# Two-layer recurrent and retention token mixer with top-2 expert routing

A Trainium2 kernel in raw Bass, and a series of changes to it. Each change is traced through the code, then its result is given.

Each of two layers projects 768 tokens through streamed weights, runs a gated recurrence and a retention branch, merges both into `xT`, and then routes every token to two of 32 experts. SP issues weight loads, spills and stores, PE multiplies and transposes into PSUM, ACT and DVE evacuate and combine, and Pool builds and issues the indirect transfers. The expert stage works on blocks of 128 slots, two blocks to a trip of a register-bounded loop, with double buffers `XB`, `XT`, `WE` and `YB`. All engines share one large SBUF `arena`, and named semaphores with cumulative counts order every reuse. On ACT and DVE, `link` makes an instruction's completion visible to the next one on the same engine.

## The inputs

The reference program's inputs, by name, type and shape:

~~~text
x: float32 [1, 512, 1024]
c: float32 [1, 1024]
ctx: float32 [1, 256, 1024]
c_ctx: float32 [1024]
w_mod: float32 [2, 1024, 6144]
b_mod: float32 [2, 6144]
norm_mix_w: float32 [2, 1024]
norm_ffn_w: float32 [2, 1024]
w_in: float32 [2, 1024, 7680]
hgrn_lb_logits: float32 [2, 2, 512]
hgrn_norm_w: float32 [2, 512]
ret_decay_logit: float32 [2, 2, 4]
ret_gn_w: float32 [2, 1024]
w_o_hgrn: float32 [2, 512, 1024]
w_o_ret: float32 [2, 1024, 1024]
w_out: float32 [2, 1024, 1024]
router_group_w: float32 [2, 1024, 4]
router_group_b: float32 [2, 4]
router_expert_w: float32 [2, 1024, 32]
router_expert_b: float32 [2, 32]
expert_w_gate: float32 [2, 32, 1024, 256]
expert_w_up: float32 [2, 32, 1024, 256]
expert_w_down: float32 [2, 32, 256, 1024]
final_norm_w: float32 [1024]
~~~

## The kernel

This version passes the check below. Parts that the changes do not touch are left out, as marked.

~~~python
from contextlib import ExitStack
import concourse.bass as bass
from concourse import mybir
F32 = mybir.dt.float32
BF16 = mybir.dt.bfloat16
I32 = mybir.dt.int32
U32 = mybir.dt.uint32
ALU = mybir.AluOpType
ACT = mybir.ActivationFunctionType
AX = mybir.AxisListType
P = 128
D = 1024
KD = D // P
LAT, CTX = 512, 256
TOK = CTX + LAT
TT = TOK // P
DEPTH = 2
SEG = ((0, CTX, 1), (CTX, TOK, 0))
HEADS = 4
DV = 256
C = 64
LEVELS = 6
PART = 256
NPART = TOK // PART
UNITS = HEADS * 2 * NPART
EPS = 1e-6
F_MIN = 1e-30
QSCALE = float(P) ** -0.5
NG, NPG = 4, 8
NE = NG * NPG
DE = 256
BLK = 128
TOPK = 2
NBMAX = NE + TOPK * TOK // BLK
NBMAX += NBMAX % 2
CAP = NBMAX * BLK
XW = TOK + P
GROUPS = [("ff", 512, 0), ("fb", 1024, 0), ("q", 0, 0), ("v", 1536, 1), ("g", 2048, 0),
          ("rq", 2560, 0), ("rk", 3072, 0), ("rv0", 3584, 1), ("rv1", 4096, 1), ("rg0", 4608, 0), ("rg1", 5120, 0),
          ("ga0", 5632, 0), ("ga1", 6144, 0), ("gb0", 6656, 0), ("gb1", 7168, 0)]
NHG = 5
TILES = [(g, m) for g, (_, _, tm) in enumerate(GROUPS) for m in range(TT // 2 if tm else 4)]
TILES_HG = sum(1 for g, _ in TILES if g < NHG)
STEPS = len(TILES) - TILES_HG
SCR = {"rq": 0, "rk": 4, "rg0": 8, "rg1": 12, "ga0": 16, "ga1": 20, "gb0": 24, "gb1": 28}
UNIT_AT = {u * STEPS // UNITS: u for u in range(UNITS)}
NMOD = 6 * D // 512
USES = NMOD + len(GROUPS) + 4
V_BMOD, V_MIX, V_FFN, V_HGN, V_GN, V_FIN, V_RB, V_LB, V_N = 0, 48, 56, 64, 68, 76, 84, 85, 101
PER_LAYER = {}
for _n, _names in (
        (NMOD, "mod_mm mod_ev"), (len(TILES), "proj_mm proj_ev"), (KD, "y_mm y_ev out_mm sq_mix sq_ffn"),
        (16 * 12, "vec_ld"), (1, "final_vec idx0 plan slots vec_mm modT_mm ms_mix ms_ffn rstd_mix rstd_ffn lg_mm lgT Lg_mm rank_mm amod"),
        (16 * STEPS // 2, "spill0 spill1"), (16, "wohg mc_ld idx_clr idxs"), (HEADS, "hgate oT_mm hr"), (32, "rc_ld"),
        (HEADS * TT, "pv_mm rg_done on ro_ev roT_mm rvar rr"), (48 * HEADS // 2, "rqkv0 rqkv1"), (32 * KD // 2, "gab0 gab1"),
        (2 * KD, "x_mid h_mix h_ffn hm_mix hm_ffn"), (TT, "hstg hrow_mm yc_mm"), (16 * TT // 2, "hrow0 hrow1"),
        (32 * TT, "idx_sc"), (KD * TT, "x_end"), (UNITS, "ql kl f k k1 lnf dd ee"),
        (2 * UNITS, "sc_ev sc_mm kT kT_mm pS_mm scT o_mmh o_evh"), (13 * 2 * HEADS, "S"), (8 * HEADS, "rsc_ev rsc_mm"),
        (2 * HEADS, "rot_mm rot"), (2, "Mb gd gx"), (2 * TT, "yc"), (3, "pre pre_a"), (4 * HEADS, "dt"), (4 * TT, "m8"),
        (32 * TT // 2, "yg0 yg1")):
    for _name in _names.split():
        PER_LAYER[_name] = _n
def unit(u):
    h, r = divmod(u, 2 * NPART)
    d, n = divmod(r, NPART)
    part = n if d == 0 or n == 0 else NPART - n
    return h, d, n, part
def build(nc, a):
    with ExitStack() as ctx:
        def sb(name, shape, dt=F32):
            return ctx.enter_context(nc.sbuf_tensor(name, shape, dt))
        sems = {}
        def sem(name):
            if name not in sems:
                sems[name] = ctx.enter_context(nc.semaphore(name))
            return sems[name]
        def after(name, L, n):
            return sem(name), L * PER_LAYER.get(name, 0) + n
        xT = sb("xT", [P, KD, TOK])
        hT = sb("hT", [P, KD, TOK])
        ring = sb("ring", [P, 2, KD, 512])
        cst = sb("cst", [P, 2 * P + 2 * 7 * C])
        ident, meanw = cst[:, 0:P], cst[:, P:2 * P]
        masks = [cst[:, 2 * P + i * 7 * C:2 * P + (i + 1) * 7 * C].rearrange("p (l t) -> p l t", l=7) for i in range(2)]
        eps = sb("eps", [P, 1])
        ccrow = sb("ccrow", [16, P])
        cT = sb("cT", [P, 16])
        vrow = sb("vrow", [V_N, P])
        vec = sb("vec", [P, V_N])
        modT = sb("modT", [P, 48, 2])
        amod = sb("amod", [P, 2, KD, 2])
        lbm = sb("lbm", [P, 4, 8])
        dec = sb("dec", [P, 6, 8])
        wrt = sb("wrt", [P, KD, NG + NE])
        AR = 29000
        arena = sb("arena", [P, AR])
        def ar(off, n, **kw):
            assert off + n <= AR
            v = arena[:, off:off + n]
            return v.rearrange("p (a b) -> p a b", **kw) if kw else v
# ... lines 101 to 107 left out
        E = ar(15360, 8 * PART, a=8)
        QL = ar(17408, 7 * PART, a=7)
        KL = ar(19200, 7 * PART, a=7)
# ... lines 111 to 118 left out
        S = ar(22924, 3 * P, a=3)
        oacc = ar(23308, TT * P, a=TT)
        stage = [ar(24076, 1024), ar(25100, 1024)]
        junk = ar(26124, P)
        ss = ar(26252, 16)
# ... lines 124 to 127 left out
        PT = ar(6656, 3584)
# ... lines 129 to 132 left out
        XX, XP, XN = [rc[:, 1152 + i * XW:1152 + (i + 1) * XW] for i in range(3)]
# ... lines 134 to 140 left out
        WE = [ar(i * 6144, 6144) for i in range(2)]
        XB = [ar(12288 + i * 1024, 1024) for i in range(2)]
        XT = [ar(14336 + i * 1024, 1024, a=8) for i in range(2)]
        sg = [ar(16384 + i * 256, 256) for i in range(2)]
        hid = [ar(16896 + i * 256, 256) for i in range(2)]
        hidT = [ar(17408 + i * 256, 256, a=2) for i in range(2)]
        YB = [ar(17920 + i * 1024, 1024) for i in range(2)]
        mc = ar(20000, P + NBMAX * NE + NE + NBMAX)
        tri, jm = mc[:, 0:P], mc[:, P:P + NBMAX * NE].rearrange("p (j e) -> p j e", e=NE)
        io = mc[:, P + NBMAX * NE:P + NBMAX * NE + NE]
        lgT = ar(21700, TOK)
        Lg = ar(22470, TT * 36, a=TT)
        ro = ar(22700, 2300)
        hstg = [ar(25000, 1024), ar(26024, 1024)]
        nil = sb("nil", [P, 4])
        trib = sb("trib", [P, 2 * P], BF16)
        Mb = sb("Mb", [P, TT, NE], BF16)
        u8 = sb("u8", [P, 2 * TT, 8], U32)
        slots = sb("slots", [P, 4, TT], U32)
        tokid = sb("tokid", [P, TT], I32)
        idx0 = sb("idx0", [P, NBMAX], I32)
        idxs = sb("idxs", [P, NBMAX], I32)
        idxc = sb("idxc", [P, 2], I32)
        ebi = sb("ebi", [1, NBMAX + 2], I32)
        ps = ctx.enter_context(nc.psum_tensor("ps", [P, 8, 512], F32))
        def pair(b):
            return ps[:, b:b + 2, :].rearrange("p b n -> p (b n)")
        def tokens(b):
            return pair(b)[:, 256:1024]
        def dram(name, shape, dt=F32):
            return nc.dram_tensor(name, shape, dt, kind="Internal").ap()
        scr = dram("scr", (32, P, TOK))
        scrv = dram("scrv", (TOK, 1024))
        hrow = dram("hrow", (TOK, D))
        yrow = dram("yrow", (CAP, D))
        idxd = [dram(f"idxd{i}", (CAP, 1), I32) for i in range(DEPTH)]
        def uses(L):
            out = [a["w_mod"][L][:, g * 512:(g + 1) * 512] for g in range(NMOD)]
            out += [a["w_in"][L][:, c:c + 512] for _, c, _ in GROUPS]
            out += [a[n][L][:, c:c + 512] for n in ("w_o_ret", "w_out") for c in (0, 512)]
            return [x.rearrange("(k p) n -> p k n", p=P) for x in out]
        def used(L, n):
            if n < NMOD:
                return after("mod_mm", L, n + 1)
            n -= NMOD
            if n < len(GROUPS):
                return after("proj_mm", L, 1 + max(i for i, (g, _) in enumerate(TILES) if g == n))
            n -= len(GROUPS)
            return after("y_mm", L, 4 * (n + 1)) if n < 2 else after("out_mm", L, 4 * (n - 1))
        stream = [(L, n, x) for L in range(DEPTH) for n, x in enumerate(uses(L))]
        def ring_ready(eng, L, n):
            i = L * USES + n
            eng.wait_ge(sem(f"ring{i % 2}"), 16 * (i // 2 + 1))
        def reg_wait(eng, s, v, least=1):
            eng.wait_ge(s, v)
            if not isinstance(v, int):
                eng.wait_ge(s, least)
        def ret_transposes(pe, L, i):
            pe.wait_ge(*after("ro_ev", L, i + 1))
            if i >= 2:
                pe.wait_ge(*after("rg_done", L, i - 1))
            for e in range(2):
                mm = pe.transpose(ps[:, 6 + i % 2, e * P:(e + 1) * P], on[:, i % 2, e * P:(e + 1) * P], ident)
            mm.then_inc(sem("roT_mm"), 1)
        def head_gate(dve, L, h):
            dve.wait_ge(*after("oT_mm", L, h + 1))
            dve.scalar_tensor_tensor(out=hgate[:, h, :], in0=pair(6)[:, 0:TOK], scalar=vec[:, V_HGN + h:V_HGN + h + 1],
                                     in1=hgate[:, h, :], op0=ALU.mult, op1=ALU.mult).then_inc(sem("hgate"), 1)
        def ret_gate(dve, L, i):
            h, t = divmod(i, TT)
            dve.wait_ge(*after("roT_mm", L, i + 1))
            for e in range(2):
                x = rgate[:, 2 * h + e, t * P:(t + 1) * P]
                ins = dve.scalar_tensor_tensor(out=x, in0=ps[:, 6 + i % 2, e * P:(e + 1) * P], scalar=vec[:, V_GN + 2 * h + e:V_GN + 2 * h + e + 1],
                                               in1=x, op0=ALU.mult, op1=ALU.mult)
            ins.then_inc(sem("rg_done"), 1)
        block = ctx.enter_context(nc.Block())
        @block.sync
        def _(sp):
            def fill(i):
                if i >= len(stream):
                    return
                if i >= 2:
                    sp.wait_ge(*used(*stream[i - 2][:2]))
                sp.dma_start(ring[:, i % 2], stream[i][2]).then_inc(sem(f"ring{i % 2}"), 16)
# ... lines 226 to 232 left out
            for L in range(DEPTH):
# ... lines 234 to 251 left out
                for k, (g, m) in enumerate(TILES):
                    i = k - TILES_HG
                    if i >= 0:
                        sp.wait_ge(*after("proj_ev", L, k + 1))
                        name, _, tm = GROUPS[g]
                        if tm:
                            c0 = 512 if name == "rv1" else 0
                            dst = scrv[2 * m * P:(2 * m + 2) * P, c0:c0 + 512].rearrange("(b p) n -> p b n", p=P)
                            src = stage[i % 2].rearrange("p (b n) -> p b n", b=2)
                        else:
                            dst, src = scr[SCR[name] + m], stage[i % 2][:, 0:TOK]
                        sp.dma_start(dst, src).then_inc(sem(f"spill{i % 2}"), 16)
                    if k + 1 == len(TILES) or TILES[k + 1][0] != g:
                        fill(base + NMOD + g + 2)
                sp.wait_ge(*after("proj_mm", L, len(TILES)))
# ... lines 267 to 281 left out
                for m in range(KD):
                    if m >= 2:
                        sp.wait_ge(*after("y_ev", L, m - 1))
                    sp.dma_start(gab[m % 2][:, 0], scr[16 + m]).then_inc(sem(f"gab{m % 2}"), 16)
                    sp.dma_start(gab[m % 2][:, 1], scr[24 + m]).then_inc(sem(f"gab{m % 2}"), 16)
# ... lines 287 to 294 left out
                for t in range(TT):
                    sp.wait_ge(*after("hstg", L, t + 1))
                    sp.dma_start(hrow[t * P:(t + 1) * P, :], hstg[t % 2]).then_inc(sem(f"hrow{t % 2}"), 16)
                sp.wait_ge(*after("idx_sc", L, 16 * 2 * TT))
                sp.dma_start(idxs[:], idxd[L].rearrange("(p j) o -> p (j o)", p=P)).then_inc(sem("idxs"), 16)
                sp.wait_ge(*after("plan", L, 1))
                npairs = sp.value_load(ebi[0:1, NBMAX:NBMAX + 1], min_val=NE // 2, max_val=NBMAX // 2)
                last = sp.value_load(ebi[0:1, NBMAX + 1:NBMAX + 2], min_val=NE - 2, max_val=NBMAX - 2)
                def weights(i, b, which):
                    e = sp.value_load(ebi[0:1, bass.ds(2 * i + b, 1)], min_val=0, max_val=NE - 1)
                    w = WE[b]
                    if not isinstance(i, int):
                        sp.wait_ge(sem(f"d_mm{L}" if which else f"g_mm{L}"), 2 * i + b - 1)
                    if which == 0:
                        for n, o in (("expert_w_gate", 0), ("expert_w_up", 256)):
                            dst = w[:, 0:4096].rearrange("p (k n) -> p k n", k=8)[:, :, o:o + 256]
                            src = a[n][L].rearrange("e (p k) n -> e p k n", k=8)[bass.ds(e, 1)].rearrange("e p k n -> (e p) k n")
                            sp.dma_start(dst, src).then_inc(sem(f"wgu{b}_{L}"), 16)
                    else:
                        src = a["expert_w_down"][L].rearrange("e (p k) n -> e p (k n)", k=2)[bass.ds(e, 1)].rearrange("e p n -> (e p) n")
                        sp.dma_start(w[:, 4096:6144], src).then_inc(sem(f"wd{b}_{L}"), 16)
                def stores(i, b, j):
                    reg_wait(sp, sem(f"yev_a{L}"), 2 * i + b + 1)
                    reg_wait(sp, sem(f"yev_v{L}"), 2 * i + b + 1)
                    dst = yrow[bass.ds(j * BLK, BLK), :]
                    sp.dma_start(dst, YB[b]).then_inc(sem(f"yst{b}_{L}"), 16)
                for b in range(2):
                    weights(0, b, 0)
                    weights(0, b, 1)
                with sp.Fori(1, npairs) as i:
                    for b in range(2):
                        weights(i, b, 0)
                    for b in range(2):
                        weights(i, b, 1)
                        stores(i - 1, b, 2 * i + b - 2)
                for b in range(2):
                    sp.wait_ge(sem(f"yev_a{L}"), last + b + 1)
                    sp.wait_ge(sem(f"yev_v{L}"), last + b + 1)
                    sp.dma_start(yrow[bass.ds((last + b) * BLK, BLK), :], YB[b]).then_inc(sem(f"yst{b}_{L}"), 16)
            for t in range(LAT // P):
                sp.wait_ge(sem("o_ev"), t + 1)
                sp.dma_start(a["out"][0, t * P:(t + 1) * P, :], hstg[t % 2]).then_inc(sem(f"o_st{t % 2}"), 16)
            for i in range(2):
                sp.wait_ge(sem(f"o_st{i}"), 16 * (LAT // P // 2))
        @block.tensor
        def _(pe):
            def seg_mm(bank, lhsT, rhs, first, last):
                for s0, s1, _ in SEG:
                    b, c = (bank, 256) if s0 == 0 else (bank + 1, 0)
                    mm = pe.matmul(ps[0:lhsT.shape[1], b, c:c + s1 - s0], lhsT, rhs[:, s0:s1], start=first, stop=last)
                return mm
            def norm_sum(tag, L):
                for m in range(KD):
                    pe.wait_ge(*after(f"sq{tag}", L, m + 1))
                    mm = seg_mm(0, meanw, hT[:, m, :], m == 0, m == KD - 1)
                mm.then_inc(sem(f"ms{tag}"), 1)
# ... lines 351 to 360 left out
            for L in range(DEPTH):
# ... lines 362 to 381 left out
                def head_transposes(h):
                    pe.wait_ge(*after("on", L, TT * (h + 1)))
                    for t in range(TT):
                        mm = pe.transpose(pair(6)[:, t * P:(t + 1) * P], oacc[:, t, :], ident)
                    mm.then_inc(sem("oT_mm"), 1)
# ... lines 387 to 454 left out
                for h in range(HEADS):
# ... lines 456 to 459 left out
                    for i in range(2):
                        pe.matmul(ps[:, i, :], perm, qk[:, i, CTX:TOK], start=True, stop=True).then_inc(sem("rot_mm"), 1)
                    pe.wait_ge(*after("rot", L, 2 * (h + 1)))
                    for n, (s0, q0, q1) in enumerate(SCORES):
                        i = 8 * h + n
                        if n >= 4 or h:
                            pe.wait_ge(*after("rsc_ev", L, i - 3))
                        pe.matmul(ps[:, n % 4, 0:q1 - q0], qk[:, 1, s0:s0 + P], qk[:, 0, q0:q1],
# ... lines 468 to 487 left out
                for m in range(KD):
# ... lines 489 to 492 left out
                    if m >= 2:
                        pe.wait_ge(*after("y_ev", L, m - 1))
                    for k in range(4):
                        seg_mm(b, wohg[:, k, m * P:(m + 1) * P], hgate[:, k, :], k == 0, k == 3)
                    for k in range(KD):
                        mm = seg_mm(b + 2, r[:, k, (m % 4) * P:(m % 4 + 1) * P], rgate[:, k, :], k == 0, k == KD - 1)
                    mm.then_inc(sem("y_mm"), 1)
                pe.wait_ge(*after("y_ev", L, KD))
                for m in range(KD):
                    if m % 4 == 0:
# ... lines 503 to 530 left out
                                  start=t2 == 0, stop=t2 == t)
                for t in range(TT):
                    mm = pe.matmul(ps[:, 2, TT * NE:(TT + 1) * NE], trib[:, P:2 * P], Mb[:, t, :], start=t == 0, stop=t == TT - 1)
                mm.then_inc(sem("rank_mm"), 1)
                pe.wait_ge(*after("plan", L, 1))
                pe.wait_ge(*after("hstg", L, TT))
                npairs = pe.value_load(ebi[0:1, NBMAX:NBMAX + 1], min_val=NE // 2, max_val=NBMAX // 2)
                def blocks(i):
                    first = isinstance(i, int)
                    for b in range(2):
                        j = 2 * i + b
                        reg_wait(pe, sem(f"xg{b}_{L}"), 16 * i + 16, 16)
                        if not first or b:
                            reg_wait(pe, sem(f"xt_a{L}"), j)
                            reg_wait(pe, sem(f"xt_v{L}"), j)
                        for k in range(KD):
                            mm = pe.transpose(pair(0)[:, k * P:(k + 1) * P], XB[b][:, k:D:KD], ident)
                        mm.then_inc(sem(f"xt_mm{L}"), 1)
                    for b in range(2):
                        j = 2 * i + b
                        reg_wait(pe, sem(f"wgu{b}_{L}"), 32 * i + 32, 32)
                        reg_wait(pe, sem(f"xt_a{L}"), j + 1)
                        reg_wait(pe, sem(f"xt_v{L}"), j + 1)
                        for k in range(KD):
                            mm = pe.matmul(ps[:, 2 + b, :], XT[b][:, k, :], WE[b][:, k * 512:(k + 1) * 512], start=k == 0,
                                           stop=k == KD - 1)
                        mm.then_inc(sem(f"g_mm{L}"), 1)
                    for b in range(2):
                        j = 2 * i + b
                        reg_wait(pe, sem(f"hid{L}"), j + 1)
                        for k in range(2):
                            mm = pe.transpose(ps[:, 4, k * P:(k + 1) * P], hid[b][:, k:DE:2], ident)
                        mm.then_inc(sem(f"ht_mm{L}"), 1)
                        reg_wait(pe, sem(f"hidT{L}"), j + 1)
                        reg_wait(pe, sem(f"wd{b}_{L}"), 16 * i + 16, 16)
                        if not first or b:
                            reg_wait(pe, sem(f"yev_a{L}"), j)
                            reg_wait(pe, sem(f"yev_v{L}"), j)
                        for n in range(2):
                            for k in range(2):
                                mm = pe.matmul(ps[:, 5 + n, :], hidT[b][:, k, :],
                                               WE[b][:, 4096 + k * 1024 + n * 512:4096 + k * 1024 + (n + 1) * 512],
                                               start=k == 0, stop=k == 1)
                        mm.then_inc(sem(f"d_mm{L}"), 1)
                blocks(0)
                with pe.Fori(1, npairs) as i:
                    blocks(i)
                for t in range(TT):
# ... lines 579 to 595 left out
        def _(act):
            chain = [0]
            def link(ins):
                chain[0] += 1
                ins.then_inc(sem("act_chain"), 1)
                act.wait_ge(sem("act_chain"), chain[0])
            def norm_squares(tag, L):
                for m in range(KD):
                    act.activation(hT[:, m, :], xT[:, m, :], ACT.Square).then_inc(sem(f"sq{tag}"), 1)
            def norm_rstd(tag, L):
                act.wait_ge(*after(f"ms{tag}", L, 1))
                link(act.activation(rstd, tokens(0), ACT.Ln, bias=eps[:]))
                act.activation(rstd, rstd, ACT.Exp, scale=-0.5).then_inc(sem(f"rstd{tag}"), 1)
# ... lines 609 to 621 left out
            for L in range(DEPTH):
# ... lines 623 to 637 left out
                def unit_log(u):
                    act.wait_ge(*after("f", L, u + 1))
                    act.activation(gg[:, :, 1:C + 1], ff.rearrange("p (c t) -> p c t", t=C), ACT.Ln).then_inc(sem("lnf"), 1)
                def unit_exp(u):
                    act.wait_ge(*after("dd", L, u + 1))
                    act.activation(E, E, ACT.Exp).then_inc(sem("ee"), 1)
                def head_norm(h):
                    act.wait_ge(*after("o_evh", L, 12 * (h + 1)))
                    for t in range(TT):
                        link(act.activation(junk, oacc[:, t, :], ACT.Square, accum_out=ss[:, t:t + 1]))
                    link(act.activation(ss[:, 8:8 + TT], ss[:, 0:TT], ACT.Ln, scale=1.0 / P, bias=eps[:]))
                    act.activation(ss[:, 8:8 + TT], ss[:, 8:8 + TT], ACT.Exp, scale=-0.5).then_inc(sem("hr"), 1)
                for k, (g, m) in enumerate(TILES):
                    name, _, tm = GROUPS[g]
                    b = 2 * (k % 2)
                    st = k - TILES_HG
                    if st == 0:
                        if L == 0:
                            act.wait_ge(sem("yclr"), 16 * (NBMAX - NE))
                        unit_log(0)
                        unit_exp(0)
                    act.wait_ge(*after("proj_mm", L, k + 1))
                    src = tokens(b)
                    if name in ("ff", "fb"):
                        ins = act.activation(sig[name == "fb"][:, m, :], src, ACT.Sigmoid)
                    elif name == "q":
                        ins = act.activation(hq[:, m, :], src, ACT.Silu)
                    elif name == "g":
                        ins = act.activation(hgate[:, m, :], src, ACT.Silu)
                    elif name == "v":
                        ins = act.activation(hv[:, 2 * m:2 * m + 2, :], ps[:, b:b + 2, :], ACT.Copy)
                    else:
# ... lines 670 to 672 left out
                        if tm:
                            ins = act.activation(stage[st % 2], pair(b), fn)
                        else:
                            ins = act.activation(stage[st % 2][:, 0:TOK], src, fn, scale=QSCALE if name == "rq" else 1.0)
                    ins.then_inc(sem("proj_ev"), 1)
                    if st in UNIT_AT:
# ... lines 679 to 713 left out
                act.activation(ro[:, 32:32 + TT], ro[:, 32:32 + TT], ACT.Exp).then_inc(sem("gx"), 1)
                act.wait_ge(*after("plan", L, 1))
                npairs = act.value_load(ebi[0:1, NBMAX:NBMAX + 1], min_val=NE // 2, max_val=NBMAX // 2)
                def blocks(i):
                    first = isinstance(i, int)
                    for b in range(2):
                        j = 2 * i + b
                        if not first:
                            reg_wait(act, sem(f"g_mm{L}"), j - 1)
                        reg_wait(act, sem(f"xt_mm{L}"), j + 1)
                        act.activation(XT[b][:, 0:4, :], ps[:, 0, :].rearrange("p (k t) -> p k t", k=4), ACT.Copy).then_inc(sem(f"xt_a{L}"), 1)
                    for b in range(2):
                        j = 2 * i + b
                        if not first:
                            reg_wait(act, sem(f"hid{L}"), j - 1)
                        reg_wait(act, sem(f"g_mm{L}"), j + 1)
                        act.activation(sg[b], ps[:, 2 + b, 0:DE], ACT.Silu).then_inc(sem(f"sg{L}"), 1)
                    for b in range(2):
                        j = 2 * i + b
                        if not first:
                            reg_wait(act, sem(f"yst{b}_{L}"), 16 * i, 16)
                        reg_wait(act, sem(f"d_mm{L}"), j + 1)
                        act.activation(YB[b][:, 0:512], ps[:, 5, :], ACT.Copy).then_inc(sem(f"yev_a{L}"), 1)
                blocks(0)
                with act.Fori(1, npairs) as i:
                    blocks(i)
            act.wait_ge(*after("x_end", DEPTH - 1, KD * TT))
            norm_squares("_fin", 0)
            norm_rstd("_fin", 0)
            for t in range(LAT // P):
                act.wait_ge(sem("o_mm"), t + 1)
                if t >= 2:
# ... lines 746 to 748 left out
        def _(dve):
            chain = [0]
            def link(ins):
                chain[0] += 1
                ins.then_inc(sem("dve_chain"), 1)
                dve.wait_ge(sem("dve_chain"), chain[0])
            def norm_scale(tag, L, w):
                dve.wait_ge(*after(f"rstd{tag}", L, 1))
                for m in range(KD):
                    for s0, s1, s in SEG:
                        dve.scalar_tensor_tensor(out=hT[:, m, s0:s1], in0=xT[:, m, s0:s1], scalar=w(m, s),
                                                 in1=rstd[:, s0:s1], op0=ALU.mult, op1=ALU.mult).then_inc(sem(f"hm{tag}"), 1)
# ... lines 761 to 767 left out
            for L in range(DEPTH):
# ... lines 769 to 839 left out
                def queries(u):
                    h, d, n, part = unit(u)
                    dve.wait_ge(*after("ee", L, u + 1))
                    q = hq[:, h, part * PART:(part + 1) * PART].unsqueeze(1).to_broadcast([P, 7, PART])
                    dve.scalar_tensor_tensor(out=QL, in0=E[:, d:d + 7, :], scalar=QSCALE, in1=q, op0=ALU.mult,
                                             op1=ALU.mult).then_inc(sem("ql"), 1)
# ... lines 846 to 880 left out
                for k, (g, m) in enumerate(TILES):
                    st = k - TILES_HG
                    if st not in UNIT_AT:
                        continue
                    u = UNIT_AT[st]
# ... lines 886 to 892 left out
                    if u % 6 == 5:
                        dve.wait_ge(*after("hr", L, u // 6 + 1))
                        for t in range(TT):
                            dve.tensor_scalar(oacc[:, t, :], oacc[:, t, :], ss[:, 8 + t:9 + t], None, ALU.mult).then_inc(sem("on"), 1)
                head_gate(dve, L, HEADS - 1)
                for h in range(HEADS):
                    dve.wait_ge(*after(f"rqkv{h % 2}", L, 48 * (h // 2 + 1)))
                    dve.wait_ge(*after("rc_ld", L, 32))
                    for i in range(2):
                        x = rqk[h % 2][:, i, CTX:TOK]
                        dve.wait_ge(*after("rot_mm", L, 2 * h + i + 1))
                        if i or h or L:
                            dve.wait_ge(*after("rot", L, 2 * h + i))
                        link(dve.tensor_tensor(rtmp, ps[:, i, :], sinT, ALU.mult))
                        link(dve.tensor_tensor(x, x, cosT, ALU.mult))
                        dve.tensor_tensor(x, x, rtmp, ALU.add).then_inc(sem("rot"), 1)
                    dve.wait_ge(*after("rot", L, 2 * h + 2))
                    dve.wait_ge(*after("dt", L, 4 * (h + 1)))
                    link(dve.tensor_tensor(Wd, Wd, wtmp, ALU.mult))
                    link(dve.tensor_tensor(Wd[:, 384:512], Wd[:, 384:512], ident, ALU.add))
                    link(dve.tensor_tensor(Dc, Dc, dtmp, ALU.add))
                    def scores(n):
                        s0, q0, q1 = SCORES[n]
                        i = 8 * h + n
# ... lines 917 to 936 left out
                    for n in range(8):
                        scores(n)
                    for t in range(TT):
                        ret_norm(TT * h + t)
                        if TT * h + t:
                            ret_gate(dve, L, TT * h + t - 1)
                ret_gate(dve, L, HEADS * TT - 1)
                for m in range(KD):
                    b = 4 * (m % 2)
                    dve.wait_ge(*after("y_mm", L, m + 1))
                    dve.wait_ge(*after(f"gab{m % 2}", L, 32 * (m // 2 + 1)))
                    if m or L:
                        dve.wait_ge(*after("y_ev", L, m))
                    link(dve.tensor_tensor(ytmp, tokens(b), gab[m % 2][:, 0], ALU.mult))
                    link(dve.tensor_tensor(merged[:, m, :], tokens(b + 2), gab[m % 2][:, 1], ALU.mult))
                    dve.tensor_tensor(merged[:, m, :], merged[:, m, :], ytmp, ALU.add).then_inc(sem("y_ev"), 1)
                for m in range(KD):
                    dve.wait_ge(*after("out_mm", L, m + 1))
                    for s0, s1, s in SEG:
                        dve.scalar_tensor_tensor(out=xT[:, m, s0:s1], in0=tokens(2 * (m % 2))[:, s0:s1], scalar=modT[:, 16 + m, s:s + 1],
                                                 in1=xT[:, m, s0:s1], op0=ALU.mult, op1=ALU.add).then_inc(sem("x_mid"), 1)
                norm_scale("_ffn", L, lambda m, s: amod[:, 1, m, s:s + 1])
                dve.wait_ge(*after("mc_ld", L, 16))
                dve.wait_ge(*after("Lg_mm", L, 1))
                link(dve.tensor_copy(Lg, ps[:, 1, 0:TT * 36].rearrange("p (t e) -> p t e", e=36)))
                def r_(off, n, **kw):
                    v = ro[:, off:off + n]
                    return v.rearrange("p (a b) -> p a b", **kw) if kw else v
# ... lines 965 to 974 left out
                sl = r_(1410, 4 * TT, a=4)
                ebf = r_(1440, NBMAX + 2)
                link(dve.memset(pad, -3.0e38))
                link(dve.tensor_copy(pad[:, :, 0:NG], Lg[:, :, 0:NG]))
# ... lines 979 to 1022 left out
                for n in range(1, TT):
                    link(dve.tensor_scalar(bs, cnt, float(n * BLK), None, ALU.is_gt))
                    link(dve.tensor_tensor(nb, nb, bs, ALU.add))
                link(dve.tensor_tensor_scan(inc, one32, nb, 0.0, ALU.mult, ALU.add))
                link(dve.tensor_tensor(bs, inc, nb, ALU.subtract))
                for c0 in range(0, NBMAX, NBMAX // 2):
                    n2 = NBMAX // 2
                    jt = r_(1500, n2 * NE, a=n2)
                    link(dve.tensor_tensor(jt, jm[:, c0:c0 + n2, :], inc.unsqueeze(1).to_broadcast([P, n2, NE]), ALU.is_ge))
                    link(dve.tensor_reduce(ebf[:, c0:c0 + n2], jt, AX.X, ALU.add))
                link(dve.tensor_scalar(ebf[:, 0:NBMAX], ebf[:, 0:NBMAX], float(NE - 1), None, ALU.min))
                hb = mc[:, P + NBMAX * NE + NE:P + NBMAX * NE + NE + NBMAX]
                link(dve.tensor_tensor(hb, hb, inc[:, NE - 1:NE].to_broadcast([P, NBMAX]), ALU.is_lt))
                link(dve.tensor_reduce(ebf[:, NBMAX:NBMAX + 1], hb[:, 0:NBMAX:2], AX.X, ALU.add))
                link(dve.tensor_scalar(ebf[:, NBMAX + 1:NBMAX + 2], ebf[:, NBMAX:NBMAX + 1], 2.0, -2.0, ALU.mult, ALU.add))
                dve.tensor_copy(ebi[0:1, :], ebf[0:1, :]).then_inc(sem("plan"), 1)
                for i, O in enumerate((O1, O2)):
                    for dst, tab in ((rk, rank), (bb, bs.unsqueeze(1).to_broadcast([P, TT, NE]))):
                        t4 = tmp4.rearrange("p (a b) -> p a b", a=TT)
                        link(dve.tensor_tensor(t4, O, tab, ALU.mult))
                        link(dve.tensor_reduce(dst[:, i, :], t4, AX.X, ALU.add))
                link(dve.tensor_scalar(rj, rk, float(BLK), None, ALU.is_ge))
                for n in range(2, TT):
                    link(dve.tensor_scalar(t6, rk, float(n * BLK), None, ALU.is_ge))
                    link(dve.tensor_tensor(rj, rj, t6, ALU.add))
                link(dve.tensor_tensor(bb, bb, rj, ALU.add))
                link(dve.tensor_scalar(rj, rj, float(-BLK), None, ALU.mult))
                link(dve.tensor_tensor(rk, rk, rj, ALU.add))
                link(dve.tensor_scalar(t6, bb, float(BLK), None, ALU.mult))
                link(dve.tensor_tensor(sl[:, 0:2, :], t6, rk, ALU.add))
                link(dve.tensor_scalar(t6, rk, float(NBMAX), None, ALU.mult))
                link(dve.tensor_tensor(sl[:, 2:4, :], t6, bb, ALU.add))
                dve.tensor_copy(slots[:], sl).then_inc(sem("slots"), 1)
                npairs = dve.value_load(ebi[0:1, NBMAX:NBMAX + 1], min_val=NE // 2, max_val=NBMAX // 2)
                def blocks(i):
                    first = isinstance(i, int)
                    for b in range(2):
                        j = 2 * i + b
                        if not first:
                            reg_wait(dve, sem(f"g_mm{L}"), j - 1)
                        reg_wait(dve, sem(f"xt_mm{L}"), j + 1)
                        dve.tensor_copy(XT[b][:, 4:8, :], ps[:, 1, :].rearrange("p (k t) -> p k t", k=4)).then_inc(sem(f"xt_v{L}"), 1)
                    for b in range(2):
                        j = 2 * i + b
                        reg_wait(dve, sem(f"sg{L}"), j + 1)
                        if not first:
                            reg_wait(dve, sem(f"ht_mm{L}"), j - 1)
                        dve.tensor_tensor(hid[b], ps[:, 2 + b, DE:2 * DE], sg[b], ALU.mult).then_inc(sem(f"hid{L}"), 1)
                    for b in range(2):
                        j = 2 * i + b
                        reg_wait(dve, sem(f"ht_mm{L}"), j + 1)
                        dve.tensor_copy(hidT[b], ps[:, 4, 0:256].rearrange("p (k t) -> p k t", k=2)).then_inc(sem(f"hidT{L}"), 1)
                        if not first:
                            reg_wait(dve, sem(f"yst{b}_{L}"), 16 * i, 16)
                        reg_wait(dve, sem(f"d_mm{L}"), j + 1)
                        dve.tensor_copy(YB[b][:, 512:1024], ps[:, 6, :]).then_inc(sem(f"yev_v{L}"), 1)
                blocks(0)
                with dve.Fori(1, npairs) as i:
                    blocks(i)
                for t in range(TT):
                    s = 1 if t < CTX // P else 0
                    dve.wait_ge(*after(f"yg{t % 2}", L, 32 * (t // 2 + 1)))
                    if t >= 2:
                        dve.wait_ge(*after("yc_mm", L, t - 1))
                    y = WE[t % 2]
# ... lines 1088 to 1095 left out
                                                 in1=x, op0=ALU.mult, op1=ALU.add).then_inc(sem("x_end"), 1)
                dve.wait_ge(*after("x_end", L, KD * TT))
                dve.memset(gg[:, 0, 0:1], 0.0).then_inc(sem("final_vec"), 1)
                dve.wait_ge(*after("final_vec", L, 1))
            dve.wait_ge(sem("rstd_fin"), 1)
            for m in range(KD):
                for s0, s1, s in SEG:
                    dve.scalar_tensor_tensor(out=hT[:, m, s0:s1], in0=xT[:, m, s0:s1], scalar=vec[:, V_FIN + m:V_FIN + m + 1],
                                             in1=rstd[:, s0:s1], op0=ALU.mult, op1=ALU.mult).then_inc(sem("h_fin"), 1)
        @block.gpsimd
        def _(pool):
            def after_wait(s, v, c=1):
                pool.wait_ge(s, v)
                pool.tensor_tensor(nil[:, c:c + 1], nil[:, 0:1], nil[:, 0:1], ALU.add)
            pool.memset(nil[:], 0.0).then_inc(sem("clr"), 1)
            pool.memset(stage[0], 0.0).then_inc(sem("clr"), 1)
            pool.wait_ge(sem("clr"), 2)
            for j in range(NE, NBMAX):
                pool.dma_start(yrow[j * BLK:(j + 1) * BLK, :], stage[0]).then_inc(sem("yclr"), 16)
            pool.iota(tokid[:], pattern=[[P, TT]], base=0, channel_multiplier=1).then_inc(sem("tokid"), 1)
            for L in range(DEPTH):
                pool.memset(idx0[:], 0).then_inc(sem("idx0"), 1)
                for u in range(UNITS):
                    h, d, n, part = unit(u)
                    pool.wait_ge(*after("ee", L, u + 1))
                    pool.wait_ge(*after("k", L, u + 1))
                    if u:
                        pool.wait_ge(*after("o_mmh", L, 2 * u))
                    pool.tensor_tensor(KL, E[:, 1 - d:8 - d, :], kk.unsqueeze(1).to_broadcast([P, 7, PART]),
                                       ALU.mult).then_inc(sem("kl"), 1)
                pool.wait_ge(*after("slots", L, 1))
                pool.wait_ge(*after("idx_clr", L, 16))
                pool.wait_ge(sem("tokid"), 1)
                for t in range(TT):
                    for i in range(2):
                        pool.indirect_dma_start(
                            out=idxd[L], out_offset=bass.IndirectOffsetOnAxis(ap=slots[:, 2 + i, t:t + 1], axis=0),
                            in_=tokid[:, t:t + 1], in_offset=None).then_inc(sem("idx_sc"), 16)
                pool.wait_ge(*after("idxs", L, 16))
                for i in range(2):
                    pool.wait_ge(*after(f"hrow{i}", L, 16 * (TT // 2)))
                npairs = pool.value_load(ebi[0:1, NBMAX:NBMAX + 1], min_val=NE // 2, max_val=NBMAX // 2)
                def blocks(i):
                    for b in range(2):
                        j = 2 * i + b
                        if not isinstance(i, int):
                            reg_wait(pool, sem(f"xt_mm{L}"), j - 1)
                        pool.tensor_copy(idxc[:, b:b + 1], idxs[:, bass.ds(j, 1)]).then_inc(sem(f"idxc{L}"), 1)
                        after_wait(sem(f"idxc{L}"), j + 1)
                        pool.indirect_dma_start(
                            out=XB[b], out_offset=None, in_=hrow,
                            in_offset=bass.IndirectOffsetOnAxis(ap=idxc[:, b:b + 1].bitcast(U32), axis=0)).then_inc(sem(f"xg{b}_{L}"), 16)
                blocks(0)
                with pool.Fori(1, npairs) as i:
                    blocks(i)
                for b in range(2):
                    after_wait(sem(f"yst{b}_{L}"), 16 * npairs, 2 + b)
                for t in range(TT):
                    if t >= 2:
                        pool.wait_ge(*after("yc", L, 2 * (t - 1)))
                    for i in range(2):
                        pool.indirect_dma_start(
                            out=WE[t % 2][:, i * D:(i + 1) * D], out_offset=None, in_=yrow,
                            in_offset=bass.IndirectOffsetOnAxis(ap=slots[:, i, t:t + 1], axis=0)).then_inc(sem(f"yg{t % 2}"), 16)
def HEADS_S(u, n):
    scan, part = divmod(u, NPART)
    return 13 * scan + 1 + 4 * part + n
SCORES = [(s, CTX, TOK) for s in range(0, TOK, P)] + [(s, 0, CTX) for s in range(0, CTX, P)]
PT_AT = [sum(q1 - q0 for _, q0, q1 in SCORES[:n]) for n in range(len(SCORES))]
_INS = ["x", "c", "ctx", "c_ctx", "w_mod", "b_mod", "norm_mix_w", "norm_ffn_w", "w_in", "hgrn_lb_logits", "hgrn_norm_w",
        "ret_decay_logit", "ret_gn_w", "w_o_hgrn", "w_o_ret", "w_out", "router_group_w", "router_group_b",
        "router_expert_w", "router_expert_b", "expert_w_gate", "expert_w_up", "expert_w_down", "final_norm_w"]
def tables():
# ... lines 1169 to 1174 left out
    for d in range(2):
# ... lines 1176 to 1182 left out
        cst[:, 2 * P + d * 7 * C:2 * P + (d + 1) * 7 * C] = np.tile(m.reshape(C, -1), (2, 1))
# ... lines 1184 to 1197 left out
    rc[:, 1152 + 2 * XW:] = np.maximum(-xx, 0)
    mc = np.zeros((P, P + NBMAX * NE + NE + NBMAX), f)
    mc[:, 0:P] = np.triu(np.ones((P, P)), 1)
    mc[:, P:P + NBMAX * NE] = np.repeat(np.arange(NBMAX), NE)[None, :]
    mc[:, P + NBMAX * NE:P + NBMAX * NE + NE] = np.arange(NE)[None, :]
    mc[:, P + NBMAX * NE + NE:] = np.arange(NBMAX)[None, :]
    return {"cst": cst, "rc": rc, "mc": mc}
def kernel(**inputs):
# ... lines 1206 to 1213 left out
    for name, x in data.items():
        arrays[f"in_{name}"] = x
        aps[name] = nc.dram_tensor(f"in_{name}", x.shape, _mybir.dt.from_np(x.dtype), kind="ExternalInput").ap()
    aps["out"] = nc.dram_tensor("out_0", (1, LAT, D), _mybir.dt.float32, kind="ExternalOutput").ap()
# ... lines 1218 to 1221 left out
~~~

## The check

Each version is built for the chip and then run in the instruction-level simulator with its race detector on. The run must end, and the outputs must be finite and agree with the reference within bounds. A version can fail by a data race (a PSUM bank conflict among them), a semaphore race, a deadlock, NaN or inf, wrong values, a read of memory that it has not written, or a refusal by the build. The simulator fills memory that was never written with NaN and refuses most reads of bytes that still belong to an earlier tile.

## Change 1, to the kernel above

~~~diff
--- before.py
+++ after.py
@@ -1141,7 +1141,8 @@
                         if not isinstance(i, int):
                             reg_wait(pool, sem(f"xt_mm{L}"), j - 1)
                         pool.tensor_copy(idxc[:, b:b + 1], idxs[:, bass.ds(j, 1)]).then_inc(sem(f"idxc{L}"), 1)
-                        after_wait(sem(f"idxc{L}"), j + 1)
+                        pool.wait_ge(sem(f"idxc{L}"), j + 1)
+                        pool.wait_ge(*after("plan", L, 1))
                         pool.indirect_dma_start(
                             out=XB[b], out_offset=None, in_=hrow,
                             in_offset=bass.IndirectOffsetOnAxis(ap=idxc[:, b:b + 1].bitcast(U32), axis=0)).then_inc(sem(f"xg{b}_{L}"), 16)
@@ -1149,7 +1150,7 @@
                 with pool.Fori(1, npairs) as i:
                     blocks(i)
                 for b in range(2):
-                    after_wait(sem(f"yst{b}_{L}"), 16 * npairs, 2 + b)
+                    pool.wait_ge(sem(f"yst{b}_{L}"), 16 * npairs)
                 for t in range(TT):
                     if t >= 2:
                         pool.wait_ge(*after("yc", L, 2 * (t - 1)))
~~~

On Pool, the change replaces both `after_wait` calls by plain waits, so the additions into `nil` no longer follow them, and puts a wait on `plan` before each gather into `XB`. Two things are to be checked: whether each gather reads `idxc` only after the `tensor_copy` that fills it, and whether the gathers from `yrow` start only after every store counted in `yst{b}_{L}`.

`pool.tensor_copy(idxc[:, b:b + 1], ...)` increments `idxc{L}` by one, and the copies run j = 0, 1, 2 and on. The count reaches j + 1 only when copy j has completed, and `pool.wait_ge(sem(f"idxc{L}"), j + 1)` stands between that copy and its gather. The wait on `plan` asks for L + 1. DVE increments `plan` ahead of `slots`, and Pool has already waited for `slots`, so it holds nothing up. Copy j + 2 reuses the column only after `xt_mm{L}` >= j + 1, when PE has transposed the rows that gather j fetched. The first place holds; the removed additions touched only `nil`.

SP stores one block per `b` in each of trips 1 to npairs - 1 and one more per `b` behind its loop. That makes npairs stores of 16 increments, so 16 * npairs is the whole count of `yst{b}_{L}` and is reached only with every store landed. Both waits precede `for t in range(TT)` on Pool, so the second place holds too.

Verdict: it passes the check.

Result: the version passed the check.

## Change 2, to the kernel above

~~~diff
--- before.py
+++ after.py
@@ -1149,7 +1149,7 @@
                 with pool.Fori(1, npairs) as i:
                     blocks(i)
                 for b in range(2):
-                    after_wait(sem(f"yst{b}_{L}"), 16 * npairs, 2 + b)
+                    after_wait(sem(f"yst{b}_{L}"), 16 * npairs)
                 for t in range(TT):
                     if t >= 2:
                         pool.wait_ge(*after("yc", L, 2 * (t - 1)))
~~~

The change lets the two `after_wait` calls behind Pool's loop use the default column 1 of `nil` instead of columns 2 and 3. Two things are to be checked: whether successive Pool writes to `nil[:, 1:2]` are ordered against each other, and whether the gathers from `yrow` still start only after all stores counted in both `yst{b}_{L}` semaphores.

For block j Pool runs the copy into `idxc`, the addition into `nil[:, 1:2]`, and the gather. The addition has no `then_inc`. Inside the loop, addition j + 1 waits for `idxc{L}` >= j + 2; that increment comes from copy j + 1, which stands behind addition j, so each rewrite is covered. Behind the loop no further copy stands ahead of the two calls. The call for b = 0 waits on `yst0`, whose last store goes back through `yev`, PE and the last pair's gathers to the `idxc` count of the last copy. The addition behind that copy lies outside this chain. The write after `yst0` therefore meets the last loop addition on the same column, unordered. The call for b = 1 repeats the fault against the call before it, one instruction later.

The waits on `yst{b}_{L}` themselves are unchanged, 16 * npairs for each `b` ahead of the gathers, so the second place holds. By the Trainium skill's page "GPSIMD Engine Reference" each core serves its own 16 partitions in turn, and both writes store 0.0, so a chip takes no harm; the race check is what is violated.

Verdict: it fails with a data race.

Result: the version failed with a data race.

~~~text
RaceCondition: Single-core race (core 0)
WRITE(nil) without proper synchronization with prior op WRITE(nil) which is Pool instruction #152, but this WRITE is only synchronized with Pool instructions through #151.
Prior Instruction I-14354 :  PL TensorTensor wait:S[idxc0]>=R[Pool_tmp_14351] out=[dt.float32@nil_set+1:[[4, 128], [1, 1]]] in=[dt.float32@nil_set:[[4, 128], [1, 1]], dt.float32@nil_set:[[4, 128], [1, 1]]] op=AluOpType.add 
Current Instruction I-14363 :  PL TensorTensor wait:S[yst0_0]>=R[Pool_tmp_14360] out=[dt.float32@nil_set+1:[[4, 128], [1, 1]]] in=[dt.float32@nil_set:[[4, 128], [1, 1]], dt.float32@nil_set:[[4, 128], [1, 1]]] op=AluOpType.add 
~~~

## Change 3, to the kernel above

~~~diff
--- before.py
+++ after.py
@@ -152,7 +152,7 @@
         Lg = ar(22470, TT * 36, a=TT)
         ro = ar(22700, 2300)
         hstg = [ar(25000, 1024), ar(26024, 1024)]
-        nil = sb("nil", [P, 4])
+        nil = sb("nil", [P, 2])
         trib = sb("trib", [P, 2 * P], BF16)
         Mb = sb("Mb", [P, TT, NE], BF16)
         u8 = sb("u8", [P, 2 * TT, 8], U32)
@@ -1104,9 +1104,9 @@
                                              in1=rstd[:, s0:s1], op0=ALU.mult, op1=ALU.mult).then_inc(sem("h_fin"), 1)
         @block.gpsimd
         def _(pool):
-            def after_wait(s, v, c=1):
+            def after_wait(s, v):
                 pool.wait_ge(s, v)
-                pool.tensor_tensor(nil[:, c:c + 1], nil[:, 0:1], nil[:, 0:1], ALU.add)
+                pool.tensor_tensor(nil[:, 1:2], nil[:, 0:1], nil[:, 0:1], ALU.add)
             pool.memset(nil[:], 0.0).then_inc(sem("clr"), 1)
             pool.memset(stage[0], 0.0).then_inc(sem("clr"), 1)
             pool.wait_ge(sem("clr"), 2)
@@ -1149,7 +1149,7 @@
                 with pool.Fori(1, npairs) as i:
                     blocks(i)
                 for b in range(2):
-                    after_wait(sem(f"yst{b}_{L}"), 16 * npairs, 2 + b)
+                    after_wait(sem(f"yst{b}_{L}"), 16 * npairs)
                 for t in range(TT):
                     if t >= 2:
                         pool.wait_ge(*after("yc", L, 2 * (t - 1)))
~~~

The change narrows `nil` to two columns, removes the column argument of `after_wait`, and makes every call write column 1. Two things are to be checked: whether successive Pool writes to `nil[:, 1:2]`, above all the two behind the loop, are ordered against each other, and whether every remaining access to `nil` stays inside its two columns.

Every call of `after_wait` now adds into `nil[:, 1:2]`, and that addition increments no semaphore. Between two loop calls stands a `tensor_copy` that increments `idxc{L}`. Addition j + 1 waits for that copy's count, j + 2, and the copy stands behind addition j on Pool, so loop writes are ordered. After the last trip the order is copy 2 * npairs - 1, its addition, its gather, then the call for `yst0`. That wait leads back from SP's last store through `YB`, the down matmuls and the transposes of both blocks to the last gathers, which stand on the last copy's `idxc` count. It proves the copy finished, not the addition after it. The first write behind the loop thus lands on column 1 with the last loop write unsynchronized. The write for `yst1` has the same fault against the one for `yst0`, but comes later.

The remaining accesses are `nil[:]`, column 0 and column 1, so the two-column width is respected. The values are all 0.0 + 0.0, and each core handles its own partitions, so a chip would keep correct data; the detector's ordering rule is broken.

Verdict: it fails with a data race.

Result: the version failed with a data race.

~~~text
RaceCondition: Single-core race (core 0)
WRITE(nil) without proper synchronization with prior op WRITE(nil) which is Pool instruction #152, but this WRITE is only synchronized with Pool instructions through #151.
Prior Instruction I-14354 :  PL TensorTensor wait:S[idxc0]>=R[Pool_tmp_14351] out=[dt.float32@nil_set+1:[[2, 128], [1, 1]]] in=[dt.float32@nil_set:[[2, 128], [1, 1]], dt.float32@nil_set:[[2, 128], [1, 1]]] op=AluOpType.add 
Current Instruction I-14363 :  PL TensorTensor wait:S[yst0_0]>=R[Pool_tmp_14360] out=[dt.float32@nil_set+1:[[2, 128], [1, 1]]] in=[dt.float32@nil_set:[[2, 128], [1, 1]], dt.float32@nil_set:[[2, 128], [1, 1]]] op=AluOpType.add 
~~~

## Change 4, to the kernel above

~~~diff
--- before.py
+++ after.py
@@ -652,8 +652,6 @@
                     b = 2 * (k % 2)
                     st = k - TILES_HG
                     if st == 0:
-                        if L == 0:
-                            act.wait_ge(sem("yclr"), 16 * (NBMAX - NE))
                         unit_log(0)
                         unit_exp(0)
                     act.wait_ge(*after("proj_mm", L, k + 1))
~~~

The change removes ACT's wait on `yclr` before its first write to `stage` in the first layer, while Pool still clears `stage[0]` and copies it to the tail of `yrow`. Two things are to be checked: whether ACT writes `stage[0]` only after those copies have read it, and whether the zeros land in `yrow` before SP's stores to the same rows.

`ff`, `fb`, `q` and `g` give four tiles each and `v` gives three, so `TILES_HG` is 19. Tile k = 19 is the first of `rq`, with st = 0, and ACT writes `stage[0][:, 0:TOK]` there. Pool clears `stage[0]` and issues NBMAX - NE = 12 copies that read it, each adding 16 to `yclr`. Ahead of its write ACT waits in `unit_log(0)` for `f`, in `unit_exp(0)` for `dd`, and then for `proj_mm` >= 20. DVE and PE raise these counts, and they count no copy. ACT can overwrite `stage[0]` while DMA engines still read it, and the tail of `yrow` then receives projection values in place of zeros. This is an unordered write against a DMA read.

At the second place SP waits for `idx_sc` at 16 * 2 * TT before its expert stores. Those scatters follow the zero copies on Pool's queue. By the Trainium skill's page "DMA: Bandwidth & Descriptors" all 16 engines post their increments, each behind that engine's earlier writes. The zeros land first, so `stage[0]` alone decides.

Verdict: it fails with a data race.

Result: the version failed with a data race.

~~~text
RaceCondition: Single-core race (core 0)
WRITE(arena) without proper synchronization with prior op READ(arena) that updates yclr to 192, but this WRITE only waited on yclr >= 0. The prior op is SDMA packets on SWDGE queue 0 (qPoolDynamic) engines 0,1,2,3,4,5,6,7,8,9,10,11,12,13,14,15 (#11 on engine 0).
Prior Instruction I-14159 :  PL DMACopy out=[dt.float32@yrow_set+5636096:[[1024, 128], [1, 1024]]] in=[dt.float32@arena_set+24076:[[29000, 128], [1, 1024]]] queue=qPoolDynamic mode=Copy oob_is_err=True cce_op=AluOpType.bypass single_packet=False ant_dge_precooked=False  update:S[yclr]+=16
Current Instruction I-8453 : ACT Activation wait:S[proj_mm]>=20 out=[dt.float32@arena_set+24076:[[29000, 128], [1, 768]]] in=[dt.float32@ps_set+1280:[[4096, 128], [1, 768]], 0, 0.08838834764831845, 0] func=ActivationFunctionType.Copy  update:S[proj_ev]++1
~~~
